# A change to a kernel

A Trainium2 kernel in raw Bass. Each change is traced through the code before it is run; then its result is given, and at the end why.

## The inputs

From the reference program:

~~~python
D_MODEL = 1024
BATCH = 1
SEQ = 256
DEPTH = 1
N_MIXERS = 2
N_ATTN_LAYERS = (DEPTH + N_MIXERS - 1) // N_MIXERS
N_FOURIER_LAYERS = DEPTH // N_MIXERS
N_DIFF_HEADS = 8
DIFF_HEAD_DIM = D_MODEL // N_DIFF_HEADS // 2
DIFF_V_DIM = 2 * DIFF_HEAD_DIM
Q_BLOCK = 128
N_FOURIER_GROUPS = 4
FOURIER_GROUP_DIM = D_MODEL // N_FOURIER_GROUPS
N_EXPERT_GROUPS = 4
EXPERTS_PER_GROUP = 4
N_EXPERTS = N_EXPERT_GROUPS * EXPERTS_PER_GROUP
EXPERT_TOP_K = 2
D_EXPERT = D_MODEL // 2
N_ADA = 6
ADA_INIT_SCALE = 0.5
EPS = 1e-6
N_ATTN_HEADS = 8
ATTN_HEAD_DIM = 64
KV_LATENT = 256
N_IDX_HEADS = 8
IDX_HEAD_DIM = 32
TOPK_MAX = 256
N_RWKV_HEADS = 8
RWKV_HEAD_DIM = 64
DECAY_LORA = 64
AAA_LORA = 64
GATE_LORA = 160
N_GROUPS = 4
EXPERTS_PER_GROUP_2 = 8
N_EXPERTS_2 = N_GROUPS * EXPERTS_PER_GROUP_2
D_EXPERT_2 = 512
TOP_K_EXPERTS = 2
NORM_EPS = 1e-6
GN_EPS = 64e-5
ATTN_W = N_ATTN_HEADS * ATTN_HEAD_DIM
RWKV_W = N_RWKV_HEADS * RWKV_HEAD_DIM
IDX_Q_W = N_IDX_HEADS * IDX_HEAD_DIM
def setup_inputs(seed=0):
    out = dict(first_inputs(seed))
    for name, value in second_inputs(seed + 1).items():
        if name != "x":
            out[name + "_2"] = value
    return out
def setup_inputs(seed=0):
    import zlib
    import numpy as np
    out = dict(_drawn_inputs(seed))
    spreads = {}
    factors = {'norm_mix': 6.666,
     'norm_ffn': 4.158,
     'attn_lam_q1': 3.155,
     'attn_lam_k1': 102.712,
     'attn_lam_q2': 6.639,
     'attn_lam_k2': 8.0,
     'attn_subln': 4.716,
     'router_group_b': 8.0,
     'router_expert_b': 7.964,
     'mix_norm_g_2': 4.313,
     'kv_norm_g_2': 28.621,
     'q_norm_g_2': 30.375,
     'k_norm_g_2': 32.938,
     'rwkv_w2_2': 5.41,
     'rwkv_a0_2': 7.459,
     'rwkv_k_k_2': 200.0,
     'rwkv_k_a_2': 8.0,
     'rwkv_ln_w_2': 200.0,
     'rwkv_ln_b_2': 197.439,
     'moe_norm_g_2': 14.388,
     'router_expert_bias_2': 32.474,
     'rwkv_w0_2': 2.686}
    for name, (base, spread) in spreads.items():
        noise = np.random.default_rng([zlib.crc32(name.encode()), seed]).standard_normal(out[name].shape)
        drawn = base * np.exp(spread * noise) if base else spread * noise
        out[name] = __import__('jax').numpy.asarray(drawn.astype(out[name].dtype))
    for name, factor in factors.items():
        out[name] = (out[name] * factor).astype(out[name].dtype)
    return out
~~~

## The kernel

This version passes the check below. Parts that the changes do not touch are left out, as marked.

~~~python
import math
from contextlib import ExitStack
import numpy as np
import concourse.bass as bass
from concourse import mybir
F32 = mybir.dt.float32
I32 = mybir.dt.int32
ALU = mybir.AluOpType
ACT = mybir.ActivationFunctionType
X = mybir.AxisListType.X
P = 128
S = 256
D = 1024
NT = S // P
KC = D // P
EPS = 1e-6
CELL = 4096
SLOTS = 64
ROUNDS = S // SLOTS
FE = 512
FC = FE // P
# ... lines 22 to 32 left out
def build(nc, inp, out, debug=None, until=99):
    ctx = ExitStack()
    with ctx:
# ... lines 36 to 38 left out
        def sem(name):
            if name not in sems:
                sems[name] = nc.alloc_semaphore(name)
            return sems[name]
# ... lines 43 to 59 left out
        v_step = chain(nc.vector, "v_chain")
        p_step = chain(nc.gpsimd, "p_chain")
        ring = sb("ring", 6 * CELL)
        side = sb("side", 2 * CELL)
        acc = sb("acc", 6 * D)
        tmp = sb("tmp", CELL)
        x_sb = sb("x_sb", NT * D)
        xn_sb = sb("xn_sb", NT * D)
        hT_sb = sb("hT_sb", KC * S)
        gate_rows = sb("gate_rows", 2 * D)
        ident = sb("ident", P)
        ones = sb("ones", P)
        before = sb("before", P)
        headones = sb("headones", P)
        slot_ids = sb("slot_ids", SLOTS)
# ... lines 75 to 78 left out
        modc = sb("modc", 4 * KC)
# ... lines 80 to 85 left out
        rounds_i = sb("rounds_i", 1, I32)
# ... lines 87 to 90 left out
        x3 = x_sb[:, :].rearrange("p (t d) -> p t d", t=NT)
        xn3 = xn_sb[:, :].rearrange("p (t d) -> p t d", t=NT)
        hT = hT_sb[:, :].rearrange("p (c s) -> p c s", c=KC)
        g_b = gate_rows[:, :].rearrange("p (g d) -> p g d", g=2)
# ... lines 95 to 213 left out
        def ada_columns(pe, vecs, bank, name, chunks=None, perm=False):
# ... lines 215 to 237 left out
        def load_sqrt(act, col):
            act.activation(small[:, 16 + col:17 + col], ones[:, 0:1], ACT.Sqrt)
        def rms_scalar(act, n, scr, ready):
            for t in range(NT):
                act.wait_ge(sem(ready[0]), ready[1 + t])
                act.activation(scr[:, t * D:(t + 1) * D], x3[:, t, :], ACT.Square,
                               accum_out=small[:, 8 + t:9 + t]).then_inc(sem("ssq"), 1)
            act.wait_ge(sem("ms_done"), n + 1)
            act.activation(small[:, 12:14], small[:, 10:12], ACT.Sqrt).then_inc(sem("root"), 1)
# ... lines 247 to 288 left out
        def hT_wait(eng, n, c=KC - 1):
# ... lines 290 to 332 left out
        def load_expert(sp, k, cells):
            for i in cells:
                sp.dma_start(ring[:, i * CELL:(i + 1) * CELL], MOE[k][i % 3][i // 3:i // 3 + 1, :, :].rearrange(
                    "o (p c) n -> p (o c n)", p=P)).then_inc(
                    sem(f"moe{k}_loaded{i}"), 16)
# ... lines 338 to 374 left out
                               pattern=[[-1, P]], channel_multiplier=1).then_inc(sem("ident"), 1)
# ... lines 376 to 387 left out
            pe.wait_ge(sem("ident"), 1)
# ... lines 389 to 699 left out
        def load_router(sp, k, wg, we, bg, be):
# ... lines 701 to 705 left out
            if bg is not None:
                sp.dma_start(tmp[:, 2560:2560 + NG], bg.broadcast_to((P, NG))).then_inc(sem(f"router{k}"), 16)
            sp.dma_start(tmp[:, 2560 + NG:2560 + NG + ne], be.broadcast_to((P, ne))).then_inc(sem(f"router{k}"), 16)
        oT = hT
        def residual(v, g, i, name):
# ... lines 711 to 714 left out
            xs = x3[:, t, n * 512:(n + 1) * 512]
            v.tensor_tensor(xs, xs, y, ALU.add).then_inc(sem(name + "_x"), 1)
# ... lines 717 to 765 left out
        def output_scalar(act):
            for step in OT_STEPS:
                if step[0] in OT_SCALAR:
                    act.wait_ge(sem("oT_psum"), OT_STEPS.index(step) + 1)
                    for c in step:
                        act.activation(oT[:, c, :], ps[4 + c // 2][:, (c % 2) * S:(c % 2 + 1) * S], ACT.Copy, scale=sub08).then_inc(
# ... lines 772 to 791 left out
        QROUNDS = S // QSLOTS
        Q_TAB = QROUNDS * NE_MAX + 4
        QUAD_TABLES = [acc[:, i * NT * Q_TAB:(i + 1) * NT * Q_TAB].rearrange("p (t n) -> p t n", t=NT) for i in range(3)]
        GROUP_AT = (4, 0, 2)
        def group(g):
            s_ = g % 4
            return ring[:, GROUP_AT[s_] * CELL:(GROUP_AT[s_] + 2) * CELL] if s_ < 3 else side[:, :]
        def load_group(sp, quad, g):
            j, half = g % 6 // 2, g % 2
# ... lines 801 to 806 stand in the diff
            W_TAB = ROUNDS * ne + 2
            bias = tmp[:, 2560:2560 + NR]
            pos = pos_t[:, 0:NT * W_TAB].rearrange("p (t n) -> p t n", t=NT)
            mask = mask_t[:, 0:NT * W_TAB].rearrange("p (t n) -> p t n", t=NT)
            gate = gate_t[:, 0:NT * W_TAB].rearrange("p (t n) -> p t n", t=NT)
            at = [2600]
            def t2(*dims):
                n = int(np.prod(dims))
                a = tmp[:, at[0]:at[0] + n]
# ... lines 816 to 823 left out
            gm, em, zs, v1, m1, v2, m2, d12, w1, w2, gw = [t2(NT) for _ in range(11)]
            ohg, gs = t2(NT, NG), t2(NT, NG)
            prod = t2(NT, NG, EP)
            esel, e2, oh1, oh2, ew, em_ = [t2(NT, EP) for _ in range(6)]
            cnt, thr, rf = t2(ne), t2(4), t2(4)
            def per(a, n):
                return a.unsqueeze(2).broadcast_to((P, NT, n))
            if True:
# ... lines 832 to 838 stand in the diff
                    pe.matmul(ps[1][:, ne:2 * ne], ones[:, :], mask[:, 0, 0:ne], start=True, stop=False)
                    pe.matmul(ps[1][:, ne:2 * ne], before[:, :], mask[:, 1, 0:ne], start=False, stop=True)
                    pe.matmul(ps[1][:, 2 * ne:3 * ne], ones[:, :], mask[:, 0, 0:ne], start=True, stop=False)
                    pe.matmul(ps[1][:, 2 * ne:3 * ne], ones[:, :], mask[:, 1, 0:ne], start=False, stop=True).then_inc(
# ... lines 843 to 848 left out
                def route_vector(v):
# ... lines 850 to 897 left out
                    for q in range(1, ROUNDS):
                        v.tensor_copy(mask[:, :, q * ne:(q + 1) * ne], mask[:, :, 0:ne])
                        v.tensor_copy(gate[:, :, q * ne:(q + 1) * ne], gate[:, :, 0:ne])
                    if k == 0:
                        gate_add(v, 1, 2)
                    v.wait_ge(sem("places"), k + 1)
                    pp = ps[1][:, 0:NT * ne].rearrange("p (t n) -> p t n", t=NT)
# ... lines 905 to 915 stand in the diff
            pos, mask, gate = QUAD_TABLES
            xg = hT_sb[:, 0:1024].rearrange("p (c n) -> p c n", c=KC)
            outb = hT_sb[:, 1024:2048]
            hid = tmp[:, 0:FE]
            hidT = tmp[:, FE:2 * FE].rearrange("p (f n) -> p f n", f=FC)
            oh = tmp[:, 1024:1280].rearrange("p (t n) -> p t n", t=NT)
            ohw = tmp[:, 1280:1536].rearrange("p (t n) -> p t n", t=NT)
            pT = tmp[:, 1536:1792]
            zero = tmp[:, 1792:1792 + 512]
            y_ps, gate_ps, up_ps, out_ps = ps[0:4], ps[4], ps[5], ps[6:8]
            with nc.Block() as block:
                @block.sync
                def _(sp):
# ... lines 929 to 935 left out
                    rounds = sp.value_load(rounds_i[0:1, 0:1], min_val=1, max_val=QROUNDS)
# ... lines 937 to 945 left out
                def _(pe):
                    rounds = pe.value_load(rounds_i[0:1, 0:1], min_val=1, max_val=QROUNDS)
                    def gather(half):
                        for c in range(4 * half, 4 * half + 4):
                            for t in range(NT):
                                last = pe.matmul((gate_ps, up_ps)[half][:, (c % 4) * P:(c % 4 + 1) * P],
                                                 xn3[:, t, c * P:(c + 1) * P], oh[:, t, :],
                                                 start=(t == 0), stop=(t == NT - 1))
                        last.then_inc(sem("q_gat_psum"), 1)
                    def group_ready(i, g):
                        pe.wait_ge(sem(f"q_loaded{g % 4}"), 48 * i + 16 * (g // 4 + 1))
                    def project(i, g0, bank):
                        for half in range(2):
                            group_ready(i, g0 + half)
                            w = group(g0 + half).rearrange("p (e c n) -> p e c n", e=4, c=4)
                            for c in range(4 * half, 4 * half + 4):
                                for e in range(4):
                                    es = slice(e * QSLOTS, (e + 1) * QSLOTS)
                                    last = pe.matmul(bank[es, :], xg[:, c, es], w[:, e, c % 4, :],
                                                     start=(c == 0), stop=(c == KC - 1))
                            last.then_inc(sem("q_used"), 1)
                    def down(i, g0):
                        for half in range(2):
                            group_ready(i, g0 + half)
                            w = group(g0 + half).rearrange("p (e f n) -> p e f n", e=4, f=2)
                            for h in range(2):
                                for f in range(2 * half, 2 * half + 2):
                                    for e in range(4):
                                        es = slice(e * QSLOTS, (e + 1) * QSLOTS)
                                        last = pe.matmul(out_ps[h][es, :], hidT[:, f, es], w[:, e, f % 2, h * 512:(h + 1) * 512],
                                                         start=(f == 0), stop=(f == FC - 1))
                            last.then_inc(sem("q_used"), 1)
                    def scatter(stop):
                        for t in range(NT):
                            for h in range(2):
                                last = pe.matmul(y_ps[2 * t + h][:, :], pT[:, t * P:(t + 1) * P], outb[:, h * 512:(h + 1) * 512],
                                                 start=False, stop=stop, skip_group_check=True)
                            if stop:
                                last.then_inc(sem("q_y_done"), 1)
# ... lines 985 to 1014 left out
                    pe.wait_ge(sem("q_out0_done"), rounds * NQ + 1)
                    pe.wait_ge(sem("q_out1_done"), rounds * NQ + 1)
                    scatter(True)
                @block.scalar
                def _(act):
                    rounds = act.value_load(rounds_i[0:1, 0:1], min_val=1, max_val=QROUNDS)
                    def take(half, count):
                        act.wait_ge(sem("q_gat_psum"), count)
                        for c in range(4 * half, 4 * half + 4):
                            last = act.activation(xg[:, c, :], (gate_ps, up_ps)[half][:, (c % 4) * P:(c % 4 + 1) * P],
                                                  ACT.Identity, scale=modc[:, 2 * KC + c:2 * KC + c + 1],
                                                  bias=modc[:, 3 * KC + c:3 * KC + c + 1])
                        last.then_inc(sem("q_gat_done"), 1)
# ... lines 1028 to 1037 left out
                def _(v):
                    rounds = v.value_load(rounds_i[0:1, 0:1], min_val=1, max_val=QROUNDS)
# ... lines 1040 to 1069 left out
                    def y_of(g):
                        return tmp[:, 2304 + g * 512:2304 + (g + 1) * 512] if g < 3 else tmp[:, 0:512]
                    for g in range(5):
                        if g < 4:
                            t, h = g // 2, g % 2
                            v.wait_ge(sem("q_y_done"), t + 1)
                            v.tensor_tensor(y_of(g), y_ps[g][:, :], g_b[:, 1, h * 512:(h + 1) * 512], ALU.mult).then_inc(
                                sem("q_gy"), 1)
                        if g:
                            t, h = (g - 1) // 2, (g - 1) % 2
                            v.wait_ge(sem("q_gy"), g)
                            xs = x3[:, t, h * 512:(h + 1) * 512]
                            v.tensor_tensor(xs, xs, y_of(g - 1), ALU.add).then_inc(sem("x_new1"), 1)
        def route_quads():
            k, ne, has_bg = 1, NE_MAX, False
            EP = ne // NG
            NR = NG + ne
            bias = tmp[:, 2560:2560 + NR]
            pos, mask, gate = QUAD_TABLES
# ... lines 1089 to 1100 left out
            gm, em, zs, v1, m1, v2, m2, d12, w1, w2, gw = [t2(NT) for _ in range(11)]
# ... lines 1102 to 1104 left out
            cnt, thr, rf, first_slot = t2(1), t2(QROUNDS), t2(1), t2(QROUNDS)
            def per(a, n):
                return a.unsqueeze(2).broadcast_to((P, NT, n))
            if True:
                def route_pool(pool):
# ... lines 1110 to 1114 left out
                    pool.memset(pos, 0.0).then_inc(sem("prio"), 1)
                    pool.memset(mask, 0.0).then_inc(sem("prio"), 1)
                    pool.memset(gate, 0.0).then_inc(sem("prio"), 1)
                def route_tensor(pe):
# ... lines 1119 to 1123 left out
                    pe.matmul(ps[1][:, 2 * ne:3 * ne], ones[:, :], mask[:, 1, 0:ne], start=False, stop=True).then_inc(
# ... lines 1125 to 1132 left out
                def route_vector(v):
# ... lines 1134 to 1175 left out
                    for t in range(NT):
                        for tab in (mask, gate):
                            v.tensor_copy(tab[:, t, ne:QROUNDS * ne].rearrange("p (q e) -> p q e", q=QROUNDS - 1),
                                          tab[:, t, 0:ne].unsqueeze(1).broadcast_to((P, QROUNDS - 1, ne)))
                    v.wait_ge(sem("places"), k + 1)
                    for t in range(NT):
                        v.tensor_tensor(pos[:, t, 0:QROUNDS * ne].rearrange("p (q e) -> p q e", q=QROUNDS),
                                        ps[1][:, t * ne:(t + 1) * ne].unsqueeze(1).broadcast_to((P, QROUNDS, ne)),
                                        first_slot.unsqueeze(2).broadcast_to((P, QROUNDS, ne)), ALU.subtract)
                    v_step(v.tensor_reduce(cnt, ps[1][:, 2 * ne:3 * ne], X, ALU.max))
                    v_step(v.tensor_tensor(thr, first_slot, cnt.broadcast_to((P, QROUNDS)), ALU.is_lt))
# ... lines 1187 to 1193 stand in the diff
            mask = mask_t[:, 0:NT * W_TAB].rearrange("p (t n) -> p t n", t=NT)
            gate = gate_t[:, 0:NT * W_TAB].rearrange("p (t n) -> p t n", t=NT)
            xg = hT_sb[:, 0:1024].rearrange("p (c n) -> p c n", c=KC)
            outb = hT_sb[:, 1024:2048]
            hid = tmp[:, 0:FE]
            hidT = tmp[:, FE:2 * FE].rearrange("p (f n) -> p f n", f=FC)
# ... lines 1200 to 1206 stand in the diff
            def odd(e, j, par):
                return par == 1 and j == 0 and e in SPARE
            def flat(e, j, par):
                if odd(e, j, par):
                    return side[:, SPARE[e] * CELL:(SPARE[e] + 1) * CELL]
                return ring[:, (3 * e + j) * CELL:(3 * e + j + 1) * CELL]
            def dst(e, j, par):
                if odd(e, j, par):
                    return side[:, SPARE[e] * CELL:(SPARE[e] + 1) * CELL].rearrange("p (c n) -> p c n", c=KC)
                return expert_cell(3 * e + j)
            def loaded(e, j, par):
                return sem(f"moe{n}_odd{e}" if odd(e, j, par) else f"moe{n}_loaded{3 * e + j}")
            def wait_loaded(pe, e, j, i, par):
                own = j == 0 and e in SPARE
                pe.wait_ge(loaded(e, j, par), 16 * i + 16 if own else 32 * i + 16 * par + 16)
            def load_weights(sp, e, j, pair, par):
                w = MOE[k][j][bass.ds(2 * pair + e, 1), :, :].rearrange("o (p c) n -> p (o c n)", p=P)
                sp.dma_start(flat(e, j, par), w).then_inc(loaded(e, j, par), 16)
            def load_spared(sp, pair, it, par):
                if not isinstance(it, int):
                    sp.wait_ge(sem("gate_used" + n), it - 1)
                for e in SPARE:
                    load_weights(sp, e, 0, pair, par)
            def load_rest(sp, pair, it, par):
                for j in range(3):
                    for e in range(2):
# ... lines 1233 to 1417 stand in the diff
                if not isinstance(it, int) or it:
                    eng.wait_ge(sem("ada2_row_used"), it)
                eng.dma_start(ws, inp["ada_w_2"][0][bass.ds(it * P, P), 0:2 * D]).then_inc(sem("ada2_row_loaded"), 16)
            else:
                eng.wait_ge(sem("ada2_row_loaded"), 16 * it + 16)
                eng.scalar_tensor_tensor(a, ws, cond[:, bass.ds(it + KC, 1)], a, ALU.mult, ALU.add).then_inc(
                    sem("ada2_row_used"), 1)
        def after_first(sp, last_pair):
            sp.dma_start(g_b[:, 0, :], inp["norm_final"].rearrange("(a n) -> a n", a=1).broadcast_to((P, D))).then_inc(
                sem("nf_loaded"), 16)
            load_ada2(sp, 0)
# ... lines 1429 to 1440 stand in the diff
                attention_pool(pool)
                output_pool(pool)
                route_pool(pool)
            @block.tensor
            def _(pe):
                start_tensor(pe)
# ... lines 1447 to 1466 stand in the diff
        give_back()
        COUNTED = {
            "pj_psum": ("pj_q", "pj_q", "pj_kv", "pj_qi", "pj_ki"),
# ... lines 1470 to 1486 left out
        MIX_CELLS = 4
# ... lines 1488 to 1492 left out
        def p2_load(sp, i, dst, src):
            sp.dma_start(dst, src).then_inc(sem(f"p2_loaded{i % MIX_CELLS}"), 16)
# ... lines 1495 to 1510 left out
        def shifted_own(act, m):
            n = 32 if m == 14 else P
            act.wait_ge(sem("pj_shift"), m + 1)
            act.activation(mixed[0:n, m, :], ps[SHIFT_BANKS[m]][0:n, 0:S], ACT.Copy, scale=omm[0:n, m:m + 1]).then_inc(
# ... lines 1515 to 1546 left out
        count = [0] * MIX_CELLS
# ... lines 1548 to 1577 left out
        if True:
# ... lines 1579 to 1627 left out
            def project_tensor(pe):
# ... lines 1629 to 1663 left out
                        dots(pe, u)
                    shifted_product(pe, m)
# ... lines 1666 to 1672 stand in the diff
                    act.wait_ge(sem("pj_psum"), at("pj_q", t + 1))
                    act.activation(q_tok[:, t, :], ps[t][:, :], ACT.Copy).then_inc(sem("pj_out"), 1)
                act.wait_ge(sem("pj_psum"), at("pj_kv", 1))
                act.activation(tmp[:, 1024:1536], ps[2][:, :], ACT.Copy).then_inc(sem("pj_out"), 1)
                act.wait_ge(sem("pj_out"), at("pj_q_out", 2))
                act.activation(acc[:, 4096:5120], tmp[:, 0:1024], ACT.Square).then_inc(sem("pj_out"), 1)
# ... lines 1679 to 1687 left out
                act.activation(tmp[:, 1536:2048], ps[3][:, :], ACT.Copy).then_inc(sem("pj_out"), 1)
                act.wait_ge(sem("pj_psum"), at("pj_ki", 1))
                act.activation(kiT, ps[4][:, 0:S], ACT.Copy).then_inc(sem("pj_out"), 1)
                act.activation(w_idx, ps[4][:, S:S + 16], ACT.Copy, scale=1.0 / 16.0).then_inc(sem("pj_out"), 1)
# ... lines 1692 to 2532 left out
            def _(sp):
                project_sync(sp)
                sparse_sync(sp)
                recur_sync(sp)
                scan_sync(sp)
                merge_sync(sp)
            @block.gpsimd
            def _(pool):
                project_pool(pool)
                sparse_pool(pool)
                prepare_pool(pool)
                recur_pool(pool)
                merge_pool(pool)
                quads_pool(pool)
            @block.tensor
            def _(pe):
                project_tensor(pe)
                sparse_tensor(pe)
                prepare_tensor(pe)
                recur_tensor(pe)
                scan_tensor(pe)
                merge_tensor(pe)
                quads_tensor(pe)
            @block.scalar
            def _(act):
                project_scalar(act)
                sparse_scalar(act)
                prepare_scalar(act)
                recur_scalar(act)
                scan_scalar(act)
                merge_scalar(act)
                quads_scalar(act)
            @block.vector
            def _(v):
                project_vector(v)
                sparse_vector(v)
                prepare_vector(v)
                recur_vector(v)
                scan_vector(v)
                merge_vector(v)
                quads_vector(v)
# ... lines 2574 to 2597 left out
~~~

## The check

Each version is built for the chip and then run in the instruction-level simulator with its race detector on. The run must end, and the outputs must be finite and agree with the reference within bounds. A version can fail by a data race, a semaphore race, a deadlock, NaN or inf, wrong values, a read of memory that it has not written, or a refusal by the build. The simulator fills memory that was never written with NaN and refuses most reads of bytes that still belong to an earlier tile. The race detector takes semaphore waits and drains, with what follows from them, as order. Queue order serves between TensorE's matmuls and transposes, except in the row-tile case below; on another engine it does not order a compute instruction's write after an earlier compute instruction's read, whatever the distance. It also counts as data races, when nothing orders them, two engines on one PSUM bank and 32-partition quadrant, reads included; two matmuls from different row tiles of one tiling mode into one bank and quadrant; and two Pool instructions in which different Q7 cores both read or both write the same 16 partitions, the cores being counted from each operand's start partition. A wait on an engine's compute instruction covers its earlier compute instructions. Most reads of SBUF or PSUM bytes last written under another tensor's name are refused, padding included.

## Change 1, to the kernel above

~~~diff
--- before.py
+++ after.py
@@ -801,6 +801,13 @@
             w = MOE[1][j][bass.ds(4 * quad, 4), :, :].rearrange("e (p c) n -> p e (c n)", p=P)
             sp.dma_start(group(g).rearrange("p (e m) -> p e m", e=4), w[:, :, half * 2048:(half + 1) * 2048]).then_inc(
                 sem(f"q_loaded{g % 4}"), 16)
+        def pair_slots(v, flat_out, pos, tab):
+            out_ = flat_out.rearrange("p (t n) -> p t n", t=NT)
+            for e in range(2):
+                for t in range(NT):
+                    last = v.tensor_scalar(out_[:, t, e * SLOTS:(e + 1) * SLOTS], slot_ids[:, :], pos[:, t, e:e + 1],
+                                           tab[:, t, e:e + 1], ALU.is_equal, ALU.mult)
+            return last
         def route(k, ne, has_bg):
             EP = ne // NG
             NR = NG + ne
@@ -832,7 +839,7 @@
                 def route_pool(pool):
                     pool.iota(prio, pattern=[[-1, 8]], base=8, channel_multiplier=0,
                               allow_small_or_imprecise_dtypes=True).then_inc(sem("prio"), 1)
-                    pool.memset(acc[:, 0:2 * D], 0.0)
+                    pool.memset(acc[:, 0:2 * D], 0.0).then_inc(sem("ada2_cleared"), 1)
                 def route_tensor(pe):
                     pe.wait_ge(sem("masked"), k + 1)
                     pe.matmul(ps[1][:, 0:ne], before[:, :], mask[:, 0, 0:ne], start=True, stop=True)
@@ -905,11 +912,13 @@
                     for q in range(ROUNDS):
                         v.tensor_scalar(pos[:, :, q * ne:(q + 1) * ne], pp, -float(q * SLOTS), None, ALU.add)
                     v_step(v.tensor_reduce(cnt[:, 0:1], ps[1][:, 2 * ne:3 * ne], X, ALU.max))
+                    pair_slots(v, tmp[:, 1024:1280], pos, mask).then_inc(sem(f"oh_first{k}"), 1)
                     for q in range(1, ROUNDS):
                         v_step(v.tensor_scalar(thr[:, q:q + 1], cnt[:, 0:1], float(q * SLOTS), None, ALU.is_gt))
                     v_step(v.tensor_tensor(rf[:, 0:1], thr[:, 1:2], thr[:, 2:3], ALU.add))
                     v_step(v.tensor_tensor(rf[:, 0:1], rf[:, 0:1], thr[:, 3:4], ALU.add))
-                    v_step(v.tensor_scalar(rounds_i[:, :], rf[:, 0:1], 1.0, None, ALU.add))
+                    v.tensor_scalar(rounds_i[:, :], rf[:, 0:1], 1.0, None, ALU.add).then_inc(sem(f"rounds{k}"), 1)
+                    pair_slots(v, tmp[:, 1280:1536], pos, gate).then_inc(sem(f"oh_done{k}"), 1)
             return route_pool, route_tensor, route_scalar, route_vector
         def experts_quads(afterwards):
             NQ = NE_MAX // 4
@@ -1187,7 +1196,7 @@
                     v_step(v.tensor_reduce(rf, thr, X, ALU.add))
                     v_step(v.tensor_scalar(rounds_i[:, :], rf, 1.0, None, ALU.max))
             return route_pool, route_tensor, route_scalar, route_vector
-        def experts(k, ne, sides=None, afterwards=None, ahead=True):
+        def experts(k, ne, sides, afterwards):
             NP = ne // 2
             W_TAB = ROUNDS * ne + 2
             pos = pos_t[:, 0:NT * W_TAB].rearrange("p (t n) -> p t n", t=NT)
@@ -1200,7 +1209,6 @@
             oh = tmp[:, 1024:1280].rearrange("p (t n) -> p t n", t=NT)
             ohw = tmp[:, 1280:1536].rearrange("p (t n) -> p t n", t=NT)
             pT = tmp[:, 1536:1792]
-            zero = tmp[:, 1792:1792 + 512]
             y_ps, gate_ps, up_ps, out_ps = ps[0:4], ps[4], ps[5], ps[6:8]
             n = f"{k}"
             SPARE = {0: {0: 1}, 1: {0: 0, 1: 1}}[k]
@@ -1233,185 +1241,174 @@
                         if j or e not in SPARE:
                             sp.wait_ge(sem(("gate_used", "up_used", "down_used")[j] + n), it)
                             load_weights(sp, e, j, pair, par)
-            with nc.Block() as block:
-                @block.sync
-                def _(sp):
-                    if not ahead:
-                        load_expert(sp, k, (0, 3, 1, 4, 2, 5))
-                    if sides is not None:
-                        sides(sp, 0)
-                    load_spared(sp, 1, 1, 1)
-                    with sp.Fori(1, NP // 2) as i:
-                        for par in (1, 0):
-                            it = 2 * i - par
-                            load_spared(sp, it + 1, it + 1, 1 - par)
-                            load_rest(sp, it, it, par)
-                            if sides is not None:
-                                sides(sp, it)
-                    load_rest(sp, NP - 1, NP - 1, 1)
-                    if sides is not None:
-                        sides(sp, NP - 1)
-                    rounds = sp.value_load(rounds_i[0:1, 0:1], min_val=1, max_val=ROUNDS)
-                    with sp.If(rounds > 1):
-                        with sp.Fori(1, rounds) as q:
-                            with sp.Fori(0, NP // 2) as i:
-                                for par in range(2):
-                                    load_spared(sp, 2 * i + par, q * NP + 2 * i + par, par)
-                                    load_rest(sp, 2 * i + par, q * NP + 2 * i + par, par)
-                    sp.nop()
-                    if afterwards is not None:
-                        afterwards(sp, rounds * NP)
-                @block.tensor
-                def _(pe):
-                    rounds = pe.value_load(rounds_i[0:1, 0:1], min_val=1, max_val=ROUNDS)
-                    def gather(half):
-                        for c in range(4 * half, 4 * half + 4):
-                            for t in range(NT):
-                                last = pe.matmul((gate_ps, up_ps)[half][:, (c % 4) * P:(c % 4 + 1) * P],
-                                                 xn3[:, t, c * P:(c + 1) * P], oh[:, t, :],
-                                                 start=(t == 0), stop=(t == NT - 1))
-                        last.then_inc(sem("gat_psum" + n), 1)
-                    def project(j, bank, par):
-                        for c in range(KC):
+            def count_rounds(eng):
+                eng.wait_ge(sem("rounds" + n), 1)
+                return eng.value_load(rounds_i[0:1, 0:1], min_val=1, max_val=ROUNDS)
+            def pairs_sync(sp):
+                sp.wait_ge(sem("rounds" + n), 1)
+                sides(sp, 0)
+                load_spared(sp, 1, 1, 1)
+                with sp.Fori(1, NP // 2) as i:
+                    for par in (1, 0):
+                        it = 2 * i - par
+                        load_spared(sp, it + 1, it + 1, 1 - par)
+                        load_rest(sp, it, it, par)
+                        sides(sp, it)
+                load_rest(sp, NP - 1, NP - 1, 1)
+                sides(sp, NP - 1)
+                rounds = count_rounds(sp)
+                with sp.If(rounds > 1):
+                    with sp.Fori(1, rounds) as q:
+                        with sp.Fori(0, NP // 2) as i:
+                            for par in range(2):
+                                load_spared(sp, 2 * i + par, q * NP + 2 * i + par, par)
+                                load_rest(sp, 2 * i + par, q * NP + 2 * i + par, par)
+                sp.nop()
+                afterwards(sp, rounds * NP)
+            def pairs_tensor(pe):
+                def gather(half):
+                    for c in range(4 * half, 4 * half + 4):
+                        for t in range(NT):
+                            last = pe.matmul((gate_ps, up_ps)[half][:, (c % 4) * P:(c % 4 + 1) * P],
+                                             xn3[:, t, c * P:(c + 1) * P], oh[:, t, :],
+                                             start=(t == 0), stop=(t == NT - 1))
+                    last.then_inc(sem("gat_psum" + n), 1)
+                def project(j, bank, par, gathered=None):
+                    for c in range(KC):
+                        if gathered is not None and c % 4 == 0:
+                            pe.wait_ge(sem("gat_done" + n), gathered + c // 4 + 1)
+                        for e in range(2):
+                            last = pe.matmul(bank[e * SLOTS:(e + 1) * SLOTS, :], xg[:, c, e * SLOTS:(e + 1) * SLOTS],
+                                             dst(e, j, par)[:, c, :], start=(c == 0), stop=(c == KC - 1))
+                    return last
+                def down():
+                    for h in range(2):
+                        for f in range(FC):
                             for e in range(2):
-                                last = pe.matmul(bank[e * SLOTS:(e + 1) * SLOTS, :], xg[:, c, e * SLOTS:(e + 1) * SLOTS],
-                                                 dst(e, j, par)[:, c, :], start=(c == 0), stop=(c == KC - 1))
-                        return last
-                    def down():
+                                last = pe.matmul(out_ps[h][e * SLOTS:(e + 1) * SLOTS, :],
+                                                 hidT[:, f, e * SLOTS:(e + 1) * SLOTS],
+                                                 dst(e, 2, 0)[:, f, h * 512:(h + 1) * 512],
+                                                 start=(f == 0), stop=(f == FC - 1))
+                        if h == 0:
+                            last.then_inc(sem("out0_psum" + n), 1)
+                    last.then_inc(sem("down_used" + n), 1)
+                def own_rows():
+                    pe.wait_ge(sem("rounds" + n), 1)
+                    for t in range(NT):
                         for h in range(2):
-                            for f in range(FC):
-                                for e in range(2):
-                                    last = pe.matmul(out_ps[h][e * SLOTS:(e + 1) * SLOTS, :],
-                                                     hidT[:, f, e * SLOTS:(e + 1) * SLOTS],
-                                                     dst(e, 2, 0)[:, f, h * 512:(h + 1) * 512],
-                                                     start=(f == 0), stop=(f == FC - 1))
-                        last.then_inc(sem("down_used" + n), 1)
-                    def scatter(stop):
-                        for t in range(NT):
-                            for h in range(2):
-                                last = pe.matmul(y_ps[2 * t + h][:, :], pT[:, t * P:(t + 1) * P], outb[:, h * 512:(h + 1) * 512],
-                                                 start=False, stop=stop, skip_group_check=True)
-                            if stop:
-                                last.then_inc(sem("y_done" + n), 1)
-                    pe.wait_ge(sem("moe_zero" + n), 1)
-                    for b in range(4):
-                        pe.matmul(y_ps[b][:, :], zero[:, 0:P], zero, start=True, stop=False, skip_group_check=True)
-                    pe.wait_ge(sem("oh_done" + n), 1)
+                            pe.matmul(y_ps[2 * t + h][:, :], ident[:, :], x3[:, t, h * 512:(h + 1) * 512],
+                                      start=True, stop=False, skip_group_check=True)
+                def scatter(h, stop):
+                    for t in range(NT):
+                        last = pe.matmul(y_ps[2 * t + h][:, :], pT[:, t * P:(t + 1) * P], outb[:, h * 512:(h + 1) * 512],
+                                         start=False, stop=stop, skip_group_check=True)
+                        if stop:
+                            last.then_inc(sem("y_done" + n), 1)
+                def pair(i, par):
+                    it = 2 * i + par
+                    for e in range(2):
+                        wait_loaded(pe, e, 0, i, par)
+                    project(0, gate_ps, par, 2 * it).then_inc(sem("gate_used" + n), 1)
+                    if isinstance(it, int) and it == 0:
+                        own_rows()
+                    else:
+                        pe.wait_ge(sem("out0_done" + n), it)
+                        scatter(0, False)
+                        pe.wait_ge(sem("out1_done" + n), it)
+                        scatter(1, False)
+                    pe.wait_ge(sem("oh_done" + n), it + 1)
+                    for t in range(NT):
+                        last = pe.transpose(out_ps[1][:, t * P:(t + 1) * P], ohw[:, t, :], ident[:, :])
+                    last.then_inc(sem("pT_psum" + n), 1)
+                    for e in range(2):
+                        wait_loaded(pe, e, 1, i, par)
+                    project(1, up_ps, par).then_inc(sem("up_used" + n), 1)
+                    pe.wait_ge(sem("hid_done" + n), it + 1)
+                    for f in range(FC):
+                        last = pe.transpose(out_ps[0][:, f * P:(f + 1) * P], hid.rearrange("p (q f) -> p f q", f=FC)[:, f, :], ident[:, :])
+                    last.then_inc(sem("hidT_psum" + n), 1)
+                    pe.wait_ge(sem("oh_done" + n), it + 2)
                     gather(0)
                     gather(1)
-                    with pe.Fori(0, rounds * (NP // 2)) as i:
-                        for par in range(2):
-                            it = 2 * i + par
-                            pe.wait_ge(sem("gat_done" + n), 2 * it + 2)
-                            for e in range(2):
-                                wait_loaded(pe, e, 0, i, par)
-                            project(0, gate_ps, par).then_inc(sem("gate_used" + n), 1)
-                            pe.wait_ge(sem("out0_done" + n), it + 1)
-                            pe.wait_ge(sem("out1_done" + n), it + 1)
-                            pe.wait_ge(sem("pT_done" + n), it + 1)
-                            scatter(False)
-                            pe.wait_ge(sem("oh_done" + n), it + 1)
-                            for t in range(NT):
-                                last = pe.transpose(out_ps[1][:, t * P:(t + 1) * P], ohw[:, t, :], ident[:, :])
-                            last.then_inc(sem("pT_psum" + n), 1)
-                            for e in range(2):
-                                wait_loaded(pe, e, 1, i, par)
-                            project(1, up_ps, par).then_inc(sem("up_used" + n), 1)
-                            pe.wait_ge(sem("hid_done" + n), it + 1)
-                            for f in range(FC):
-                                last = pe.transpose(out_ps[0][:, f * P:(f + 1) * P], hid.rearrange("p (q f) -> p f q", f=FC)[:, f, :], ident[:, :])
-                            last.then_inc(sem("hidT_psum" + n), 1)
-                            pe.wait_ge(sem("oh_done" + n), it + 2)
-                            gather(0)
-                            gather(1)
-                            pe.wait_ge(sem("pT_done" + n), it + 2)
-                            pe.wait_ge(sem("hidT_done" + n), it + 1)
-                            for e in range(2):
-                                wait_loaded(pe, e, 2, i, par)
-                            down()
-                    pe.wait_ge(sem("out0_done" + n), rounds * NP + 1)
-                    pe.wait_ge(sem("out1_done" + n), rounds * NP + 1)
-                    scatter(True)
-                @block.scalar
-                def _(act):
-                    rounds = act.value_load(rounds_i[0:1, 0:1], min_val=1, max_val=ROUNDS)
-                    def take(half, count):
-                        act.wait_ge(sem("gat_psum" + n), count)
-                        for c in range(4 * half, 4 * half + 4):
-                            last = act.activation(xg[:, c, :], (gate_ps, up_ps)[half][:, (c % 4) * P:(c % 4 + 1) * P],
-                                                  ACT.Identity, scale=modc[:, 2 * KC + c:2 * KC + c + 1],
-                                                  bias=modc[:, 3 * KC + c:3 * KC + c + 1])
-                        last.then_inc(sem("gat_done" + n), 1)
-                    take(0, 1)
-                    take(1, 2)
-                    with act.Fori(0, rounds * NP) as it:
-                        act.wait_ge(sem("gate_used" + n), it + 1)
-                        act.activation(hid, gate_ps[:, :], ACT.Sigmoid).then_inc(sem("sig_done" + n), 1)
-                        take(0, 2 * it + 3)
-                        take(1, 2 * it + 4)
-                        act.wait_ge(sem("down_used" + n), it + 1)
-                        act.activation(outb[:, 512:1024], out_ps[1][:, :], ACT.Copy).then_inc(sem("out1_done" + n), 1)
-                    if k == 0:
-                        load_sqrt(act, 1)
-                @block.vector
-                def _(v):
-                    rounds = v.value_load(rounds_i[0:1, 0:1], min_val=1, max_val=ROUNDS)
-                    def slots_of(col):
-                        for e in range(2):
-                            for t in range(NT):
-                                if isinstance(col, int):
-                                    p1, m1, g1 = [a[:, t, col + e:col + e + 1] for a in (pos, mask, gate)]
-                                else:
-                                    p1, m1, g1 = [a[:, t, bass.ds(col + e, 1)] for a in (pos, mask, gate)]
-                                v.tensor_scalar(oh[:, t, e * SLOTS:(e + 1) * SLOTS], slot_ids[:, :], p1, m1,
-                                                ALU.is_equal, ALU.mult)
-                                last = v.tensor_scalar(ohw[:, t, e * SLOTS:(e + 1) * SLOTS], slot_ids[:, :], p1, g1,
-                                                       ALU.is_equal, ALU.mult)
-                        last.then_inc(sem("oh_done" + n), 1)
-                    def body(it, side):
-                        v.wait_ge(sem("sig_done" + n), it + 1)
-                        v.tensor_tensor(hid, gate_ps[:, :], hid, ALU.mult).then_inc(sem("silu" + n), 1)
-                        v.wait_ge(sem("pT_psum" + n), it + 1)
-                        v.tensor_copy(pT, out_ps[1][:, 0:256]).then_inc(sem("pT_done" + n), 1)
-                        slots_of(2 * it + 2)
-                        v.wait_ge(sem("silu" + n), it + 1)
-                        v.wait_ge(sem("up_used" + n), it + 1)
-                        v.tensor_tensor(hid, up_ps[:, :], hid, ALU.mult).then_inc(sem("hid_done" + n), 1)
-                        v.wait_ge(sem("hidT_psum" + n), it + 1)
-                        v.tensor_copy(hidT, out_ps[0][:, :].rearrange("p (f n) -> p f n", f=FC)).then_inc(
-                            sem("hidT_done" + n), 1)
-                        if side is not None:
-                            side(v, it)
-                        v.wait_ge(sem("down_used" + n), it + 1)
-                        v.tensor_copy(outb[:, 0:512], out_ps[0][:, :]).then_inc(sem("out0_done" + n), 1)
-                    v.memset(zero, 0.0).then_inc(sem("moe_zero" + n), 1)
-                    slots_of(0)
-                    v.memset(pT, 0.0).then_inc(sem("pT_done" + n), 1)
-                    v.memset(outb[:, 0:512], 0.0).then_inc(sem("out0_done" + n), 1)
-                    v.memset(outb[:, 512:1024], 0.0).then_inc(sem("out1_done" + n), 1)
-                    if sides is None:
-                        with v.Fori(0, rounds * NP) as it:
-                            body(it, None)
-                    else:
-                        with v.Fori(0, NP) as it:
-                            body(it, sides)
-                        with v.If(rounds > 1):
-                            with v.Fori(NP, rounds * NP) as it:
-                                body(it, None)
-                        v.nop()
-                    def y_of(g):
-                        return tmp[:, 2304 + g * 512:2304 + (g + 1) * 512] if g < 3 else tmp[:, 0:512]
-                    for g in range(5):
-                        if g < 4:
-                            t, h = g // 2, g % 2
-                            v.wait_ge(sem("y_done" + n), t + 1)
-                            v.tensor_tensor(y_of(g), y_ps[g][:, :], g_b[:, 1, h * 512:(h + 1) * 512], ALU.mult).then_inc(
-                                sem("gy" + n), 1)
-                        if g:
-                            t, h = (g - 1) // 2, (g - 1) % 2
-                            v.wait_ge(sem("gy" + n), g)
-                            xs = x3[:, t, h * 512:(h + 1) * 512]
-                            v.tensor_tensor(xs, xs, y_of(g - 1), ALU.add).then_inc(sem("x_new" + n), 1)
+                    pe.wait_ge(sem("pT_done" + n), it + 1)
+                    pe.wait_ge(sem("hidT_done" + n), it + 1)
+                    for e in range(2):
+                        wait_loaded(pe, e, 2, i, par)
+                    down()
+                pe.wait_ge(sem("oh_first" + n), 1)
+                gather(0)
+                gather(1)
+                pair(0, 0)
+                pair(0, 1)
+                rounds = count_rounds(pe)
+                with pe.Fori(1, rounds * (NP // 2)) as i:
+                    pair(i, 0)
+                    pair(i, 1)
+                for h in range(2):
+                    pe.wait_ge(sem(f"out{h}_done" + n), rounds * NP)
+                    scatter(h, True)
+            def pairs_scalar(act):
+                def take(half, count):
+                    act.wait_ge(sem("gat_psum" + n), count)
+                    for c in range(4 * half, 4 * half + 4):
+                        last = act.activation(xg[:, c, :], (gate_ps, up_ps)[half][:, (c % 4) * P:(c % 4 + 1) * P],
+                                              ACT.Identity, scale=modc[:, 2 * KC + c:2 * KC + c + 1],
+                                              bias=modc[:, 3 * KC + c:3 * KC + c + 1])
+                    last.then_inc(sem("gat_done" + n), 1)
+                take(0, 1)
+                take(1, 2)
+                rounds = count_rounds(act)
+                with act.Fori(0, rounds * NP) as it:
+                    act.wait_ge(sem("gate_used" + n), it + 1)
+                    act.activation(hid, gate_ps[:, :], ACT.Sigmoid).then_inc(sem("sig_done" + n), 1)
+                    take(0, 2 * it + 3)
+                    take(1, 2 * it + 4)
+                load_sqrt(act, 1)
+                for h in range(2):
+                    act.wait_ge(sem("y_done" + n), 2 * h + 2)
+                    act.activation(x3[:, 1, h * 512:(h + 1) * 512], y_ps[2 + h][:, :], ACT.Copy).then_inc(sem("x_new" + n), 1)
+            def pairs_vector(v):
+                def slots_of(col):
+                    for e in range(2):
+                        for t in range(NT):
+                            p1, m1, g1 = [a[:, t, bass.ds(col + e, 1)] for a in (pos, mask, gate)]
+                            v.tensor_scalar(oh[:, t, e * SLOTS:(e + 1) * SLOTS], slot_ids[:, :], p1, m1,
+                                            ALU.is_equal, ALU.mult)
+                            last = v.tensor_scalar(ohw[:, t, e * SLOTS:(e + 1) * SLOTS], slot_ids[:, :], p1, g1,
+                                                   ALU.is_equal, ALU.mult)
+                    last.then_inc(sem("oh_done" + n), 1)
+                def body(it, side):
+                    v.wait_ge(sem("sig_done" + n), it + 1)
+                    v.tensor_tensor(hid, gate_ps[:, :], hid, ALU.mult).then_inc(sem("silu" + n), 1)
+                    v.wait_ge(sem("pT_psum" + n), it + 1)
+                    v.tensor_copy(pT, out_ps[1][:, 0:256]).then_inc(sem("pT_done" + n), 1)
+                    slots_of(2 * it + 2)
+                    v.wait_ge(sem("silu" + n), it + 1)
+                    v.wait_ge(sem("up_used" + n), it + 1)
+                    v.tensor_tensor(hid, up_ps[:, :], hid, ALU.mult).then_inc(sem("hid_done" + n), 1)
+                    v.wait_ge(sem("hidT_psum" + n), it + 1)
+                    v.tensor_copy(hidT, out_ps[0][:, :].rearrange("p (f n) -> p f n", f=FC)).then_inc(
+                        sem("hidT_done" + n), 1)
+                    if side is not None:
+                        side(v, it)
+                    v.wait_ge(sem("out0_psum" + n), it + 1)
+                    v.tensor_tensor(outb[:, 0:512], out_ps[0][:, :], g_b[:, 1, 0:512], ALU.mult).then_inc(
+                        sem("out0_done" + n), 1)
+                    v.wait_ge(sem("down_used" + n), it + 1)
+                    v.tensor_tensor(outb[:, 512:1024], out_ps[1][:, :], g_b[:, 1, 512:1024], ALU.mult).then_inc(
+                        sem("out1_done" + n), 1)
+                rounds = count_rounds(v)
+                v.wait_ge(sem("ada2_cleared"), 1)
+                with v.Fori(0, NP) as it:
+                    body(it, sides)
+                with v.If(rounds > 1):
+                    with v.Fori(NP, rounds * NP) as it:
+                        body(it, None)
+                v.nop()
+                for h in range(2):
+                    v.wait_ge(sem("y_done" + n), 2 * h + 1)
+                    v.tensor_copy(x3[:, 0, h * 512:(h + 1) * 512], y_ps[h][:, :]).then_inc(sem("x_new" + n), 1)
+            return pairs_sync, pairs_tensor, pairs_scalar, pairs_vector
         def ada2_side(eng, it):
             ws, a = acc[:, 2 * D:4 * D], acc[:, 0:2 * D]
             if eng is nc.sync:
@@ -1429,12 +1426,14 @@
             sp.wait_ge(sem("gate_used0"), last_pair)
             load_ada2(sp, 1)
         route_pool, route_tensor, route_scalar, route_vector = route(0, 16, True)
+        pairs_sync, pairs_tensor, pairs_scalar, pairs_vector = experts(0, 16, ada2_side, after_first)
         with nc.Block() as block:
             @block.sync
             def _(sp):
                 start_sync(sp)
                 attention_sync(sp)
                 output_sync(sp)
+                pairs_sync(sp)
             @block.gpsimd
             def _(pool):
                 start_pool(pool)
@@ -1447,20 +1446,21 @@
                 attention_tensor(pe)
                 output_tensor(pe)
                 route_tensor(pe)
+                pairs_tensor(pe)
             @block.scalar
             def _(act):
                 start_scalar(act)
                 attention_scalar(act)
                 output_scalar(act)
                 route_scalar(act)
+                pairs_scalar(act)
             @block.vector
             def _(v):
                 start_vector(v)
                 attention_vector(v)
                 output_vector(v)
                 route_vector(v)
-        if until > 4:
-            experts(0, 16, sides=ada2_side, afterwards=after_first)
+                pairs_vector(v)
         if debug and until <= 5:
             debug(nc, sem, locals())
             return
@@ -1666,7 +1666,7 @@
                 for m in range(4, SHIFT_NOW):
                     shifted_product(pe, m)
             def project_scalar(act):
-                rms_scalar(act, 2, xn_sb, ("x_new0", 2, 4))
+                rms_scalar(act, 2, xn_sb, ("x_new0", 4, 4))
                 rms_scalar(act, 3, xn_sb, ("x_ready", 1, 1))
                 hT_scalar(act, 2)
                 for t in range(NT):
~~~

### Trace

1. The hunks in order.
 - New `pair_slots`: four tensor_scalar writes of `slot_ids` against `pos` and a table.
 - `route_pool`: the memset of `acc[:, 0:2*D]` now increments `ada2_cleared`.
 - `route_vector`: first `oh` in `tmp[1024:1280]` (`oh_first0`), `rounds0` on the `rounds_i` write, first `ohw` in `tmp[1280:1536]` (`oh_done0`).
 - `experts`: its block, `zero`, initial memsets and `gy` go. It returns four functions. `own_rows` seeds `ps[0:4]`; scatter splits by h; `out0_psum` is new; vector evacuates both out banks times `g_b[:, 1]`; scalar and vector copy `y_ps` to `x3`.
 - The functions join the earlier block.
 - `rms_scalar` waits for `x_new0` at 4, 4.

2. The largest loss is the block barrier before the experts. `rounds0` sits on `v.tensor_scalar(rounds_i...)`, and a wait on an engine's compute instruction covers its earlier compute instructions. SP, PE, scalar and vector all wait for it at 1 before `value_load`. Before it, PE runs only `gather(0)`, `gather(1)` and the first `project`; scalar runs only `take`.

3. Does the first gather read finished data? `oh_first0` follows the `v_step` reduce, which follows the `pos` writes; `mask` came before the `places` wait. The gather also needs `xn3`, `ps[4]` and `ps[5]` free. Router logits come from the normalised rows, and mask, places and `pos` come from the logits, so the chain ends in `oh_first0`. The exact logits lines are left out. `take` overwrites `hT_sb[0:1024]` only after `gat_psum`, behind the router's matmuls in PE order.

4. Who writes `slot_ids` before vector's new early read? Its writer is left out (in the Pool start or nearby). `route_pool` runs after `start_pool` and increments `prio` on its iota, which exists for the routing to wait on. A wait on it covers the earlier Pool writes. The waiting line itself is left out; no printed line contradicts it.

5. `pair_slots` operands: `out_` is [128, 2, 128], each write 64 columns, scalars `pos[:, t, e:e+1]` and `tab[:, t, e:e+1]`, both fp32 [P,1]. These equal the old `slots_of(0)`. Legal on vector. Routing scratch starts at 2600, clear of 1024 to 1536.

6. Is the second `ohw` write ordered after the first, which comes after `rounds0`? `body(0)` waits `pT_psum` 1; PE reached that through `oh_done` 1. Ordered.

7. Pair 0 on PE. `project(0, gate_ps, 0, 0)` waits `gat_done` 1 at c=0 and 2 at c=4. The first says `take(0)` has read `ps[4]` and written chunks 0 to 3, so writing `ps[4]` is safe; `take(1)` is reading `ps[5]`, another bank. For it=5 the waits are 11 and 12; scalar's it=4 trip does `take(0, 11)`, `take(1, 12)`, making `gat_done` 11 and 12. Last extra gather (it=NP*rounds-1) waits `oh_done` it+2, given by the first increment plus it+1 bodies.

8. `own_rows`: `ident.T @ x3` with start=True over all 512 columns of each of `ps[0:4]`. Places in `ps[1]` were reduced before `rounds0`; `gate_add(v, 1, 2)`, whatever bank it reads, also precedes it on vector. The PSUM page of the Trainium skill says a first matmul with `first_mm` overwrites and later ones add, so the scatters add to x. Nothing else starts a group in these banks.

9. Scatter counts without the three memsets: pair it scatters pair it-1. It waits `out0_done` it and `out1_done` it; body it-1 makes each equal to it. Does it miss `pT`? The old `pT_done` wait is removed there, but pair it-1 waited `pT_done` (it-1)+1 = it before `down`. Closed. `pT` is overwritten after `pT_psum`, whose transposes follow the scatter on PE. `outb[:, 0:512]` is overwritten only after `out0_psum` it+1, later than the scatter.

10. Banks 6 and 7. The transposes into `ps[7]` need vector's read of the previous `out_ps[1]`: `out1_done` it is waited. Those into `ps[6]` have `out0_done` it. `down` for h=0 writes `ps[6]` after `hidT_done` it+1, and h=1 writes `ps[7]` after `pT_done` it+1. Vector then reads `ps[6]` on `out0_psum` while PE writes `ps[7]`: different banks. The next pair's early PE writes go to `ps[4]`, which vector is not reading.

11. Gather for the next pair rewrites `ps[4]`, `ps[5]` after `hid_done` it+1 and `oh_done` it+2; both sigmoid and the two multiplies precede these. Sigmoid of it+1 writes `hid` after `gate_used`, behind the hid transposes on PE.

12. Moving the gate: y times g summed equals the scatter of outb times g, because g is per column and `pT` mixes rows only. Does `g_b[:, 1]` exist this early? `gate_add(v, 1, 2)` is earlier on vector and `count_rounds(v)` covers it. Each multiply takes one PSUM input and one SBUF input, as the PSUM page of the Trainium skill requires. `after_first` writes `g_b[:, 0]` only.

13. The side: Pool clears `acc[0:2048]`; vector waits `ada2_cleared` 1 before its first read. SP fills `acc[2048:4096]` only after `rounds0`. Sides on SP: 0, 1 to 6, 7; eight on vector. Side it's load needs `ada2_row_used` it, so the running sum is ordered.

14. Weights: pair(0,0) waits 16 on each cell; pair(0,1) waits `moe0_odd0` 16 for e=0 j=0 and 32 elsewhere; i=1 gives 32 and 48. Unchanged formulas. `ahead` was true here, so dropping its load loses nothing. SP's early wait on `rounds0` cannot cycle: routing needs none of SP's later loads.

15. The end. `scatter(0, True)` makes `y_done` 1 (`ps[0]`) then 2 (`ps[2]`); h=1 gives 3 (`ps[1]`), 4 (`ps[3]`). Vector waits 1 and 3 for `ps[0]`, `ps[1]`; scalar 2 and 4 for `ps[2]`, `ps[3]`. No shared bank. `own_rows` reads of `x3` precede these on PE. `x_new0` receives four increments from two engines in either order; is a wait at 2 ambiguous? The printed waiter now asks 4 both times, the total. Other waiters, if any, are in lines left out.

16. Deadlock run: vector body 0 needs `sig_done` 1, from `gate_used` 1, from `gat_done` 2; then `pT_psum`, `up_used`, `hidT_psum`, `out0_psum`, `down_used`, each from PE steps waiting only on earlier vector steps. No cycle.

17. Weighing: every traced wait count fits its producer and no certain fault appears. The riskiest new access is vector's early use of `slot_ids` and the other start constants inside the same block, closed by the `prio` increment behind them on Pool, though its waiting line is left out. Next is `pT` in the scatter, closed by the previous pair's `pT_done` wait. The forecast is a pass, with a data race as the remaining risk.

Verdict before the run: it passes the check (chance of passing: 82 in 100).

### Result

The version passed the check. It also gave the right result on a Trainium2 chip.

## Why change 1 passed

A near version failed with a data race:

~~~text
RaceCondition: Single-core race (core 0)
READ(acc) without proper synchronization with prior op WRITE(acc) which is Pool instruction #24, but this READ is only synchronized with Pool instructions through #23.
Prior Instruction I-382 :  PL Memset out=[dt.float32@acc_set:[[6144, 128], [1, 2048]]] mode=Const constant=0 
[cut]
~~~

From that version to this one:

~~~diff
--- before.py
+++ after.py
@@ -840,5 +840,5 @@
                     pool.iota(prio, pattern=[[-1, 8]], base=8, channel_multiplier=0,
                               allow_small_or_imprecise_dtypes=True).then_inc(sem("prio"), 1)
-                    pool.memset(acc[:, 0:2 * D], 0.0)
+                    pool.memset(acc[:, 0:2 * D], 0.0).then_inc(sem("ada2_cleared"), 1)
                 def route_tensor(pe):
                     pe.wait_ge(sem("masked"), k + 1)
@@ -1399,4 +1399,5 @@
                         sem("out1_done" + n), 1)
                 rounds = count_rounds(v)
+                v.wait_ge(sem("ada2_cleared"), 1)
                 with v.Fori(0, NP) as it:
                     body(it, sides)
~~~

The change moves the expert loop into the block that ends with routing. The loop's side work, `eng.scalar_tensor_tensor(a, ws, ..., a, ...)` with `a = acc[:, 0:2 * D]`, reads what Pool cleared. In the kernel before, the memset needed no increment, because the routing block ended before the experts' own `nc.Block()` began. That boundary is gone.

Now Pool's `.then_inc(sem("ada2_cleared"), 1)` and vector's `v.wait_ge(sem("ada2_cleared"), 1)` before the first `body(it, sides)` give the order.

The near version lacks both lines. Its message names the memset over 2048 elements of `acc` in each of 128 partitions as Pool instruction #24, and says the READ is synchronized only through #23. The memset follows the iota that increments `prio`, so #23 is likely that iota: a wait on it covers Pool's earlier instructions, not the later memset. The reader is cut from the message; it is likely vector's first `scalar_tensor_tensor`. `rounds0` cannot help: it is vector's own increment, so it brings no order with Pool beyond the waits that vector had already made, and those reach only #23.

The deciding rule comes from the check's statement and the message: a wait on an engine's compute instruction covers its earlier compute instructions, not later ones. The Trainium skill's architecture overview agrees that engines synchronize only through semaphores. The passing version ran right on a chip; the near version on a chip is not run.

The trace in hindsight. Step 13 decided it: it pairs the Pool clear with vector's wait on `ada2_cleared` before the first read.

Step 16 is false in "PE steps waiting only on earlier vector steps": PE also waits for scalar's `gat_done` and for the weight loads through `wait_loaded`. These still form no cycle.

Step 14's "i=1 gives 32 and 48" holds for `par` 0; for `par` 1 the cells outside e=0, j=0 wait for 64.

Steps 3, 4 and 12 rested on left-out lines (logits, the `slot_ids` writer and the `prio` wait, `gate_add`). The pass settles these orders for the simulator. The near message's "through #23" fits the `prio` reading of step 4.

To carry over. When work moves from a later block into the block before it, list every buffer that another engine's compute instruction prepared there and find a wait on the preparing instruction itself or on a later compute instruction of that engine, or an order that follows from other waits and drains; a wait on an earlier instruction of that engine does not cover it.
